# A change to a kernel

A Trainium2 kernel in raw Bass for eight cores. Each change is traced through the code before it is run; then its result is given, and at the end why.

## The inputs

From the reference program:

~~~python
D_MODEL = 1024
BATCH = 1
SEQ = 512
DEPTH = 1
MEM_LEN = 256
MLA_HEADS = 8
MLA_NOPE_DIM = 64
MLA_ROPE_DIM = 32
MLA_V_DIM = 64
MLA_Q_LORA = 384
MLA_KV_LORA = 256
FOX_HEADS = 8
FOX_HEAD_DIM = 64
MEM_HEADS = 4
MEM_HEAD_DIM = 128
N_BRANCHES = 3
D_FF = 2816
BLOCK_Q = 128
ROPE_THETA = 10000.0
LN_EPS = 1e-5
RMS_EPS = 1e-6
DEEPNORM_ALPHA = (2.0 * DEPTH) ** 0.25
DEEPNORM_BETA = (8.0 * DEPTH) ** -0.25
MLA_W = MLA_HEADS * MLA_V_DIM
FOX_W = FOX_HEADS * FOX_HEAD_DIM
MEM_W = MEM_HEADS * MEM_HEAD_DIM
IN_COLS = MLA_Q_LORA + MLA_KV_LORA + MLA_ROPE_DIM + 3 * FOX_W + FOX_HEADS + MEM_W + N_BRANCHES * D_MODEL
kernel_name = "hybrid_mla_fox_memxattn_macaron_deepnorm"
_drawn_inputs = setup_inputs
def setup_inputs(seed: int = 0) -> dict:
    key = jax.random.key(seed)
    ks = jax.random.split(key, 32)
    L = DEPTH
    def nrm(k, shape, scale):
        return jax.random.normal(k, shape, jnp.float32) * scale
    x = nrm(ks[0], (BATCH, SEQ, D_MODEL), 1.0)
    mem = nrm(ks[1], (BATCH, MEM_LEN, D_MODEL), 1.0)
    start = jax.random.randint(ks[2], (BATCH, 1), 0, 1024, dtype=jnp.int32)
    positions = (start + jnp.arange(SEQ, dtype=jnp.int32)[None, :]).astype(jnp.int32)
    return {
        "x": x,
        "mem": mem,
        "positions": positions,
        "ln1_g": 1.0 + nrm(ks[3], (L, D_MODEL), 0.02),
        "ln1_b": nrm(ks[4], (L, D_MODEL), 0.02),
        "ffn1_w_in": nrm(ks[5], (L, D_MODEL, 2 * D_FF), D_MODEL ** -0.5),
        "ffn1_w_down": nrm(ks[6], (L, D_FF, D_MODEL), D_FF ** -0.5 * DEEPNORM_BETA),
        "w_in": nrm(ks[7], (L, D_MODEL, IN_COLS), D_MODEL ** -0.5),
        "b_gate": nrm(ks[8], (L, N_BRANCHES * D_MODEL), 0.01),
        "mla_q_norm": 1.0 + nrm(ks[9], (L, MLA_Q_LORA), 0.02),
        "mla_w_uq": nrm(ks[10], (L, MLA_Q_LORA, MLA_HEADS * (MLA_NOPE_DIM + MLA_ROPE_DIM)), MLA_Q_LORA ** -0.5),
        "mla_kv_norm": 1.0 + nrm(ks[11], (L, MLA_KV_LORA), 0.02),
        "mla_w_ukv": nrm(ks[12], (L, MLA_KV_LORA, MLA_HEADS * (MLA_NOPE_DIM + MLA_V_DIM)), MLA_KV_LORA ** -0.5),
        "fox_b_f": 2.0 + nrm(ks[13], (L, FOX_HEADS), 0.5),
        "mem_w_kv": nrm(ks[14], (L, D_MODEL, 2 * MEM_W), D_MODEL ** -0.5),
        "w_br_mla": nrm(ks[15], (L, MLA_W, D_MODEL), MLA_W ** -0.5),
        "w_br_fox": nrm(ks[16], (L, FOX_W, D_MODEL), FOX_W ** -0.5),
        "w_br_mem": nrm(ks[17], (L, MEM_W, D_MODEL), MEM_W ** -0.5),
        "w_out": nrm(ks[18], (L, D_MODEL, D_MODEL), D_MODEL ** -0.5 * DEEPNORM_BETA),
        "ln2_g": 1.0 + nrm(ks[19], (L, D_MODEL), 0.02),
        "ln2_b": nrm(ks[20], (L, D_MODEL), 0.02),
        "ffn2_w_in": nrm(ks[21], (L, D_MODEL, 2 * D_FF), D_MODEL ** -0.5),
        "ffn2_w_down": nrm(ks[22], (L, D_FF, D_MODEL), D_FF ** -0.5 * DEEPNORM_BETA),
        "ln3_g": 1.0 + nrm(ks[23], (L, D_MODEL), 0.02),
        "ln3_b": nrm(ks[24], (L, D_MODEL), 0.02),
    }
def setup_inputs(seed=0):
    import zlib
    import numpy as np
    out = dict(_drawn_inputs(seed))
    spreads = {}
    factors = {'ln1_g': 2.942,
     'b_gate': 34.779,
     'mla_q_norm': 8.0,
     'mla_kv_norm': 8.0,
     'fox_b_f': 3.046,
     'ln2_g': 2.806,
     'ln2_b': 2.919,
     'ln3_g': 8.443,
     'ln3_b': 8.278}
    for name, (base, spread) in spreads.items():
        noise = np.random.default_rng([zlib.crc32(name.encode()), seed]).standard_normal(out[name].shape)
        drawn = base * np.exp(spread * noise) if base else spread * noise
        out[name] = __import__('jax').numpy.asarray(drawn.astype(out[name].dtype))
    for name, factor in factors.items():
        out[name] = (out[name] * factor).astype(out[name].dtype)
    return out
~~~

## The kernel

This version passes the check below. Parts that the changes do not touch are left out, as marked.

~~~python
from contextlib import ExitStack
import numpy as np
import concourse.bass as bass
from concourse import mybir
F32 = mybir.dt.float32
F32R = mybir.dt.float32r
I32 = mybir.dt.int32
ALU = mybir.AluOpType
ACT = mybir.ActivationFunctionType
AX = mybir.AxisListType
CORES = 8
P = 128
S, D, M = 512, 1024, 256
OWN = S // CORES
KD = D // P
NT = S // P
FF = 2816
NF = FF // P
HEADS, MEM_HEADS = 8, 4
NOPE, ROPE, DV = 64, 32, 64
QK_MLA = NOPE + ROPE
QL, KVL = 384, 256
KQ, KKV = QL // P, KVL // P
FOX_W = 512
ALPHA = 2.0 ** 0.25
LN_EPS, RMS_EPS = 1e-5, 1e-6
NEG = -1e30
NB = 512
CONSTS = 3 * P + OWN + 8
COLUMN_HALVES = [slice(0, NB // 2), slice(NB // 2, NB)]
LOW, HIGH = slice(0, OWN), slice(OWN, P)
C_CQ = 0
C_CKV = QL
C_KPE = QL + KVL
C_FQ = C_KPE + ROPE
C_FK = C_FQ + FOX_W
C_FV = C_FK + FOX_W
C_FLOG = C_FV + FOX_W
C_MQ = C_FLOG + HEADS
C_GATE = C_MQ + 512
UP2_HALF = FF // 2
UP2_CHUNKS = [min(NB, UP2_HALF - j) for j in range(0, UP2_HALF, NB)]
GATE_ORDER = (2, 0, 1)
RING = 4
PAIRS = [("mem", 0), ("mem", 1)] + [("mla", p) for p in range(4)] + [("fox", p) for p in range(4)]
STEPS = ["cq", "mq", "turn2", "g0_0", "mqF", "turn3", "g0_1", "fq", "ckv0", "cqF", "ckv1", "ssq", "fqF", "kf", "ssk", "L0", "uq", "L1",
         "g1_0", "T0", "uqF", "V0", "T1", "g1_1", "V1", "uK0", "uK1", "uK2", "uK3", "uV0", "uV1", "uV2", "uV3",
         "L2", "g2_0", "T2", "L3", "fk0", "V2", "T3", "L4", "g2_1", "V3", "T4", "L5", "fk1", "V4", "T5", "br0",
         "V5", "fk2", "fk3", "fv_0", "L6", "fv_1", "T6", "L7", "fv_2", "L8", "T7", "fv_3", "L9", "V6", "T8", "br1",
         "T9", "V7", "V8", "V9", "br2"]
PREPARE = {"turn3": "ckv1", "ckv0": "kf", "T0": "uK0", "uV3": "fk0", "L4": "fk1", "L5": "fk2", "T5": "fk3", "fk2": "fv_0", "fk3": "fv_1",
           "L6": "fv_2", "L7": "fv_3"}
STEP_BLOCKS = {"cq": 4, "mq": 4, "ckv0": 1, "ckv1": 1, "kf": 1, "fq": 4, "uq": KQ, "uK0": KKV}
STEP_BLOCKS |= {f"fk{j}": 1 for j in range(4)} | {f"fv_{j}": 1 for j in range(4)} | {f"br{i}": 4 for i in range(3)}
STEP_BLOCKS |= {f"g{i}_{h}": 4 for i in range(3) for h in range(2)}
BLOCK_ORDER = ([("up1", 2 * NF), ("dn1", NF), ("mk", 4), ("mv", 4)]
               + [(st, STEP_BLOCKS[st]) for st in STEPS if st in STEP_BLOCKS] + [("out", KD)]
               + [(f"{ab}{j}", KD) for j in range(len(UP2_CHUNKS)) for ab in "ab"] + [("dn2", NF)])
B, BLOCKS = {}, 0
for _name, _count in BLOCK_ORDER:
    B[_name] = BLOCKS
    BLOCKS += _count
COUNT = dict(BLOCK_ORDER)
def blocks_of(name):
    return range(B[name], B[name] + COUNT[name])
MEM_AFTER = 4
FROM, USED, USES = [], {}, {}
def use(name, blocks):
    USED[name], USES[name] = len(FROM), len(blocks)
    FROM.extend(blocks)
for _f in range(NF):
    use(f"up{_f}", [B["up1"] + 2 * _f, B["up1"] + 2 * _f + 1])
# ... lines 73 to 79 left out
def uses_of(name):
    return range(USED[name], USED[name] + USES[name])
def last_of(name):
    return USED[name] + USES[name] - 1
WIDTH = {}
# ... lines 85 to 87 left out
SPLIT = [n for name in USED for n in uses_of(name)
         if name in ("dn1", "uK0", "kf") or name[:3] in ("ckv", "fv_") or name[:2] in ("up", "mk", "mv", "fk")]
GROUPS = []
# ... lines 91 to 100 left out
BANK = {g: i % 4 for i, g in enumerate(GROUPS)}
BY_VECTOR = {g for g in GROUPS if g in ("cqF", "fv3") or g[:2] in ("uV", "br") or g[0] in "gb"}
def ordinals(names):
    return {g: i + 1 for i, g in enumerate(names)}
EMPTIED = (ordinals([g for g in GROUPS if g in BY_VECTOR])
           | ordinals([g for g in GROUPS if g not in BY_VECTOR and g not in ("out", "dn2")]))
NO_BLOCK = ordinals([g for g in GROUPS if g in ("cqF", "mqF", "ssq", "ssk", "fqF", "uqF")
                     or g[:2] == "uK" or g in ("uV0", "uV1", "uV2", "fv0", "fv1", "fv2")])
def shape_constants():
# ... lines 110 to 113 left out
    c[:, 2 * P + OWN:3 * P + OWN] = 0.5 * np.tile(np.eye(OWN), (2, 2))
# ... lines 115 to 125 left out
def causal_constants(core):
    token = (np.arange(S) + OWN * core) % S
    query = OWN * core + np.arange(P) % OWN
    mask = np.where(token[None, :] <= query[:, None], 0.0, NEG).astype(np.float32)
    seen = (token < OWN * (core + 1)).astype(np.float32)
    return mask, seen
def layer_program(nc, xT, x, memT, positions, weights, consts, mask_in, seen_in, ones_in, gate_bias, q_norm, kv_norm,
                  forget_bias, ln1_g, ln1_b, ln2_g, ln2_b, ln3_g, ln3_b, out):
    with ExitStack() as ctx:
        base = (nc.sbuf_base + 31) // 32 * 32
        limit = nc.sbuf_usable_end
        ctx.enter_context(nc.sbuf_tensor("arena", [P, (limit - base - 64) // 4], F32))
        def at(name, shape, dt, kb):
            size = 4
            for s in shape[1:]:
                size *= s
            offset = int(kb * 1024)
            assert base + offset + size <= limit, (name, base + offset + size, limit)
            return nc.alloc_sbuf_tensor_at(name, shape, dt, offset=base + offset)
        h = at("h", [P, NF, S], F32, 32)
        xstage = at("xstage", [P, KD, S], F32, 32)
# ... lines 147 to 151 left out
        xhi = at("xhi", [P, KD, S], F32R, 80)
        xlo = at("xlo", [P, KD, S], F32R, 96)
# ... lines 154 to 156 left out
        X = at("X", [P, NT, D], F32, 80)
# ... lines 158 to 220 left out
        x3 = at("x3", [P, NB], F32, 144)
        mT = at("merged_turned", [P, KD, OWN], F32, 148)
        x2T = at("x2_turned", [P, KD, OWN], F32, 150)
        hT = at("hidden_turned", [P, NF, OWN], F32, 32)
        ua = at("ua", [P, 2, NB], F32, 38)
        hid = at("hid", [P, 2, NB], F32, 42)
        raw_at = {f"s{i}": 183.75 + 4 * i for i in range(6)} | {f"r{i}": 16 + 4 * i for i in range(4)}
        raw_at |= {f"q{i}": 4 * ((i + 2) % 4) for i in range(4)} | {f"e{i}": 159 + 4 * i for i in range(6)}
        raw_at |= {f"x{i}": 48 + 4 * i for i in range(8)} | {f"a{i}": 84 + 4 * i for i in range(6)}
        raw_at |= {f"m{i}": 140 + 4 * i for i in range(2)} | {f"p{i}": 114 + 4 * i for i in range(2)}
        raw_at |= {f"k{i}": 40 + 4 * i for i in range(2)} | {"v0": 122, "u0": 128}
        RAW = {k: at(f"raw_{k}", [P, 1024], F32, o) for k, o in raw_at.items()}
        LO = {k: at(f"wlo_{k}", [P, 1024], F32R, o) for k, o in raw_at.items()}
        HI = [at(f"whi_{i}", [P, 1024], F32R, o) for i, o in enumerate((0, 4, 8, 12, 116, 120, 124))]
        K_FREE, V_FREE = USED["cq"] + 1, USED["cq"] + 15
        A_FIRST, K_LAST = USED["cq"] + 24, USED["g1_0"]
        E_FREE, A_FREE, X_FREE, P_FREE = USED["uK0"] + 24, USED["uK0"] + 34, USED["fv_3"] + 24, USED["a2"]
        def named(letter, count, first=0):
            return [f"{letter}{i}" for i in range(first, count)]
        def raw_places(n):
            places = named("s", 6) + named("r", 4)
            if n < USED["cq"] or n >= E_FREE:
                places += named("e", 6)
            elif n < USED["ckv0"]:
                places += named("e", 4)
            if K_FREE <= n < K_LAST:
# ... lines 247 to 261 left out
            if n >= A_FREE:
                places += named("a", 6)
            for j in range(4):
                if n >= X_FREE + 2 * j:
                    places += [f"x{j}", f"x{4 + j}"]
            if n >= X_FREE + 8:
                places += named("q", 4, 2)
            return places
        def oldest(choice, taken, since):
            last = {c: max([m for m, p in taken.items() if p == c and m >= since(c)], default=-1) for c in choice}
            best = min(choice, key=lambda c: last[c])
            return best, last[best]
        FIRST = 4
        again = {"e": E_FREE, "a": A_FREE}
        raw_place, raw_before, raw_lap = {}, {}, {}
        for n in range(len(FROM)):
            raw_place[n], raw_before[n] = oldest(raw_places(n), raw_place,
                                                 lambda c: again.get(c[0], 0) if n >= USED["uK0"] else 0)
            raw_lap[n] = sum(raw_place[m] == raw_place[n] for m in range(FIRST, n + 1))
        hi_place, hi_before = {}, {}
        for n in SPLIT:
            if n < FIRST - 1:
                hi_place[n], hi_before[n] = 4 + n, -1
            else:
                hi_place[n], hi_before[n] = oldest(range(4 if n < USED["cq"] else 2), hi_place, lambda c: 0)
        ps = ctx.enter_context(nc.psum_tensor("ps", [P, 8, NB], F32))
        def sem(name):
            return ctx.enter_context(nc.semaphore(name))
        w_raw = {c: sem(f"w_raw_{c}") for c in RAW}
        w_hi, w_lo_pool, w_lo_vec, w_used = sem("w_hi"), sem("w_lo_pool"), sem("w_lo_vec"), sem("w_used")
        x_in = [sem(f"x_in{k}") for k in range(KD)]
        xt_in = [sem(f"xt_in{t}") for t in range(NT)]
        c_in, k_in, mem_in = sem("c_in"), sem("k_in"), sem("mem_in")
        ln1_in, ln2_in, ln3_in = sem("ln1_in"), sem("ln2_in"), sem("ln3_in")
        tab_in, f_rows, y_out = sem("tab_in"), sem("f_rows"), sem("y_out")
        gb_in = [sem(f"gb_in{i}") for i in range(3)]
        x_hi, x_lo, zeroed = sem("x_hi"), sem("x_lo"), sem("zeroed")
        first_in = [sem(f"first_in{i}") for i in range(4 * FIRST)]
        first_hi, first_lo = sem("first_hi"), sem("first_lo")
        silu_done, h_done, hs_hi, hs_lo = sem("silu_done"), sem("h_done"), sem("hs_hi"), sem("hs_lo")
        mT_hi, mT_lo = sem("mT_hi"), sem("mT_lo")
        y_done, ln_v, ln_sd = sem("y_done"), sem("ln_v"), sem("ln_sd")
        t_done, t_hi, t_lo = sem("t_done"), sem("t_hi"), sem("t_lo")
        mem_ev = sem("mem_ev")
        grp_done, ev_act, ev_vec = sem("grp_done"), sem("ev_act"), sem("ev_vec")
        rms_v, cq_n = sem("rms_v"), sem("cq_n")
        ck_v, ck_n, ck_hi, ck_lo = sem("ck_v"), sem("ck_n"), sem("ck_hi"), sem("ck_lo")
        tab_v, tab_s, fg_s, fg_v, rot = (sem(n) for n in ("tab_v", "tab_s", "fg_s", "fg_v", "rot"))
        k_rope = sem("k_rope")
        s_done, masked, mx_done, ex_done = sem("s_done"), sem("masked"), sem("mx_done"), sem("ex_done")
# ... lines 312 to 319 left out
        low_by_pool = {n: n < USED["cq"] for n in SPLIT}
        lows = {n: sum(low_by_pool[m] == low_by_pool[n] for m in SPLIT[FIRST:] if m <= n) for n in SPLIT[FIRST:]}
        highs = ordinals(SPLIT[FIRST:])
        def wait_raw(eng, n):
            eng.wait_ge(w_raw[raw_place[n]], 16 * raw_lap[n])
        def wait_low(eng, n):
            eng.wait_ge(w_lo_pool if low_by_pool[n] else w_lo_vec, lows[n])
        def wait_group(eng, g):
            if g in NO_BLOCK:
                eng.wait_ge(grp_done, NO_BLOCK[g])
            else:
                name = {"uV3": "uK0", "fv3": "fv_3"}.get(g, g + "_1" if g[0] == "g" else g)
                eng.wait_ge(w_used, last_of(name) + 1)
        def wait_emptied(eng, g):
            if g == "out":
                eng.wait_ge(n2_v, 5)
            else:
                eng.wait_ge(ev_vec if g in BY_VECTOR else ev_act, EMPTIED[g])
        def raw_of(n):
            return RAW[raw_place[n]][:, 0:WIDTH.get(n, 1024)]
        def parts_of(n):
            return HI[hi_place[n]], LO[raw_place[n]]
        def pieces_after(k):
            first = {0: 0, 1: FIRST, 3: 2 * FIRST, 5: 3 * FIRST}
            return range(first[k], first[k] + FIRST) if k in first else ()
        def piece_columns(i):
            return slice(i // FIRST * 256, (i // FIRST + 1) * 256)
        def piece_of(place, i):
            return place[raw_place[i % FIRST]][:, piece_columns(i)]
        def turned(t):
            return ps[:, 2 * t:2 * t + 2, :].rearrange("p a (k m) -> p (a k) m", m=P)
        def pair_keys(kind):
            return M if kind == "mem" else S
        VALUES_BANK = {len(PAIRS) - 3: 5, len(PAIRS) - 1: 4}
        def values_bank(a):
            return VALUES_BANK.get(a, 7)
        blk = ctx.enter_context(nc.Block())
        @blk.sync
        def _(sp):
            def load(n):
                if n == K_FREE:
                    sp.wait_ge(hs_lo, 8)
                    sp.dma_start(lng[:], ln1_g.partition_broadcast(P)).then_inc(ln1_in, 16)
                    sp.dma_start(lnb[:], ln1_b.partition_broadcast(P)).then_inc(ln1_in, 16)
                elif n == V_FREE:
                    sp.wait_ge(w_used, last_of("dn1") + 1)
                elif n == A_FIRST:
                    sp.wait_ge(t_done, NT)
                elif n == E_FREE:
                    sp.wait_ge(pv_done, 2)
                    wait_emptied(sp, "uV3")
                    sp.wait_ge(rot, 8)
                    sp.wait_ge(f_rows, 16 * 4)
                    sp.wait_ge(k_rope, 16)
                elif n == A_FREE:
                    sp.wait_ge(pv_done, 6)
                elif n in range(X_FREE, X_FREE + 8, 2):
                    sp.wait_ge(w_used, USED["fv_0"] + (n - X_FREE) // 2 + 1)
                elif n == X_FREE + 8:
                    sp.wait_ge(w_used, last_of("fv_3") + 1)
                elif n == P_FREE:
                    sp.wait_ge(pv_done, len(PAIRS))
                if raw_before[n] >= 0:
                    sp.wait_ge(w_used, raw_before[n] + 1)
                sp.dma_start(raw_of(n), weights[FROM[n], :, 0:WIDTH.get(n, 1024)]).then_inc(w_raw[raw_place[n]], 16)
            xk = xT.rearrange("(k p) n -> k p n", p=P)
            for k in range(KD):
                sp.dma_start(xstage[:, k, :], xk[k]).then_inc(x_in[k], 16)
                for i in pieces_after(k) if k else ():
                    sp.dma_start(piece_of(RAW, i), weights[FROM[i % FIRST], :, piece_columns(i)]).then_inc(first_in[i], 16)
            for n in range(FIRST, 9):
                load(n)
            sp.dma_start(cst[:], consts).then_inc(c_in, 16)
            sp.dma_start(mask[:], mask_in).then_inc(k_in, 16)
            with nc.allow_non_contiguous_dma(reason="small per-feature parameters"):
                sp.dma_start(params[:, 0:KQ], q_norm.rearrange("(c p) -> p c", p=P)).then_inc(k_in, 16)
                sp.dma_start(params[:, KQ:KQ + KKV], kv_norm.rearrange("(c p) -> p c", p=P)).then_inc(k_in, 16)
                sp.dma_start(params[0:HEADS, 5:6], forget_bias.rearrange("(p a) -> p a", a=1)).then_inc(k_in, 16)
            sp.dma_start(seen[0:HEADS, :], seen_in.partition_broadcast(HEADS)).then_inc(tab_in, 16)
            for n in range(9, USED["up7"]):
                load(n)
                if n == 16:
                    sp.wait_ge(w_used, FIRST)
                    sp.dma_start(pos[NOPE:QK_MLA, :], positions.partition_broadcast(ROPE)).then_inc(tab_in, 16)
                if n == 13:
# ... lines 405 to 408 left out
            for t in range(NT):
                sp.dma_start(X[:, t, :], x[t * P:(t + 1) * P, :]).then_inc(xt_in[t], 16)
            for n in range(USED["dn1"] + 14, len(FROM)):
                load(n)
            sp.wait_ge(n3_v, 8)
# ... lines 414 to 416 left out
        def _(pool):
            nc.gpsimd.memset(zeros[:], 0.0).then_inc(zeroed, 1)
            for n in SPLIT[FIRST:]:
                if low_by_pool[n]:
                    pool.wait_ge(w_hi, highs[n])
                    nc.gpsimd.tensor_tensor(parts_of(n)[1][:], RAW[raw_place[n]][:], parts_of(n)[0][:].bitcast(F32),
                                            ALU.subtract).then_inc(w_lo_pool, 1)
            def by_halves(dst, src, s):
                for half, rows in enumerate((LOW, HIGH)):
                    pool.dma_start(dst[rows, :], src[half * NB:(half + 1) * NB].partition_broadcast(OWN)).then_inc(s, 16)
            pool.wait_ge(w_used, USED["dn1"])
            for i, br in enumerate(GATE_ORDER):
                if i == 2:
                    pool.wait_ge(w_used, last_of("dn1") + 1)
# ... lines 431 to 448 left out
        def _(act):
            upto = [FIRST]
            def high(n):
                wait_raw(act, n)
                if hi_before[n] >= 0:
                    act.wait_ge(w_used, hi_before[n] + 1)
                nc.scalar.activation(parts_of(n)[0][:], RAW[raw_place[n]][:], ACT.Copy).then_inc(w_hi, 1)
            def highs_through(n):
                while upto[0] < len(SPLIT) and SPLIT[upto[0]] <= n:
                    high(SPLIT[upto[0]])
                    upto[0] += 1
            def highs_after(n, stop=BLOCKS):
                while upto[0] < len(SPLIT) and SPLIT[upto[0]] < stop and hi_before[SPLIT[upto[0]]] <= n:
                    high(SPLIT[upto[0]])
                    upto[0] += 1
            def copy(dst, src, scale=None):
                if scale is None:
                    return nc.scalar.activation(dst, src, ACT.Copy)
                return nc.scalar.activation(dst, src, ACT.Copy, scale=scale)
            def load_table(func):
                nc.scalar.activation(unused, small[:, 2:3], func)
            R = slice(NOPE, QK_MLA)
            def hidden_part(f):
                act.wait_ge(h_done, f + 1)
                if f >= RING:
                    act.wait_ge(w_used, USED["dn1"] + f - RING + 1)
                copy(hhi[:, f % RING, :], h[:, f, :]).then_inc(hs_hi, 1)
            for i in range(FIRST):
                act.dma_start(piece_of(RAW, i), weights[FROM[i % FIRST], :, piece_columns(i)]).then_inc(first_in[i], 16)
            act.wait_ge(zeroed, 1)
            nc.scalar.activation(unused, zeros[:, 0:1], ACT.Silu)
            for k in range(KD):
                act.wait_ge(x_in[k], 16)
                copy(xhi[:, k, :], xstage[:, k, :]).then_inc(x_hi, 1)
                for i in pieces_after(k):
                    act.wait_ge(first_in[i], 16)
                    copy(HI[hi_place[i % FIRST]][:, piece_columns(i)], piece_of(RAW, i)).then_inc(first_hi, 1)
            highs_through(FIRST + 1)
            def mem_empty(dst, src, name):
                act.wait_ge(w_used, USED[name] + 1)
                copy(dst, src).then_inc(mem_ev, 1)
            for f in range(NF):
                na = USED[f"up{f}"]
                if f == NF - 1:
                    for g in range(RING):
                        hidden_part(g)
                act.wait_ge(w_used, na + 1)
                if f >= 2:
                    act.wait_ge(h_done, f - 1)
                nc.scalar.activation(silu[:, f % 2, :], ps[:, 2 * (f % 2), :], ACT.Silu).then_inc(silu_done, 1)
                highs_after(na + 1, USED["cq"])
                if f == MEM_AFTER - 1:
                    act.wait_ge(mem_in, 16)
                    copy(mThi[:], memstage[:]).then_inc(mT_hi, 1)
                elif MEM_AFTER < f <= MEM_AFTER + 4:
                    j = f - MEM_AFTER - 1
# ... lines 505 to 521 left out
            def deviation(q, src_sem, count, done):
                act.wait_ge(src_sem, count)
                nc.scalar.activation(rstd[0:q, 0:1], mvar[0:q, 1:2], ACT.Sqrt, bias=small[0:q, 2:3]).then_inc(done, 1)
            def turn_high(t):
                act.wait_ge(t_done, t + 1)
                if t == 0:
                    copy(xq[:], turned(0)[:, :, LOW])
                copy(x1hi[:, :, t * P:(t + 1) * P], turned(t)).then_inc(t_hi, 1)
            deviation(P, ln_v, 3, ln_sd)
            deviation(P, ln_v, 9, ln_sd)
# ... lines 532 to 534 left out
            def empty(g, dst, src, scale=None):
                wait_group(act, g)
                copy(dst, src, scale).then_inc(ev_act, 1)
            def gate_tanh(i):
                wait_emptied(act, f"g{i}")
                nc.scalar.activation(gates[:, i, :], gates[:, i, :], ACT.Tanh, scale=0.5).then_inc(gate_t, 1)
            for st in STEPS:
# ... lines 542 to 556 left out
                elif st == "kf":
                    wait_group(act, st)
                    act.wait_ge(k_in, 16 * 4)
                    nc.scalar.activation(kf[0:HEADS, :], ps[0:HEADS, bank, :], ACT.Identity,
                                         bias=params[0:HEADS, 5:6]).then_inc(fg_s, 1)
                    copy(kf[R, :], ps[R, bank, :]).then_inc(ev_act, 1)
                elif st == "ssq":
                    wait_group(act, st)
# ... lines 565 to 577 left out
                elif st[:2] == "fk":
                    j = int(st[2])
                    wait_group(act, st)
                    copy(Kfox[0:DV, 2 * j, :], ps[LOW, bank, :])
                    copy(Kfox[0:DV, 2 * j + 1, :], ps[HIGH, bank, :]).then_inc(ev_act, 1)
                    if j < 3:
                        gate_tanh(j)
                elif st == "uq":
                    empty(st, uq_sb[:], ps[:, bank, 0:HEADS * QK_MLA // 2])
                    act.wait_ge(ck_n, KKV)
                    copy(ckhi[:], craw[:]).then_inc(ck_hi, 1)
                elif st == "uqF":
                    empty(st, Qmla[0:QK_MLA, :, :].rearrange("p (b i) q -> p i b q", b=2),
                          ps[0:QK_MLA, bank, :].rearrange("p (i b q) -> p i b q", b=2, q=OWN), float(QK_MLA) ** -0.5)
                elif st[:2] == "uK":
                    p = int(st[2])
                    wait_group(act, st)
                    copy(Kmla[0:NOPE, 2 * p, :], ps[LOW, bank, :])
                    copy(Kmla[0:NOPE, 2 * p + 1, :], ps[HIGH, bank, :]).then_inc(ev_act, 1)
                elif st[:3] == "fv_":
                    if st == "fv_3":
                        for t in range(NT - 1):
                            empty(f"fv{t}", Vfox[:, t, :], ps[:, BANK[f"fv{t}"], :])
                elif st == "uV1":
                    act.wait_ge(t_done, NT)
                    copy(own[HIGH, :], X[LOW, 0, NB:D]).then_inc(own_moved, 1)
                elif st[0] == "L":
                    a = int(st[1:])
# ... lines 606 to 613 left out
                elif st[0] == "T":
# ... lines 615 to 618 left out
                    n = pair_keys(PAIRS[a][0])
                    copy(probT[:, a % 2, 0:n], ps[:, 6, 0:n]).then_inc(pt_ev, 1)
                elif st[0] == "V":
                    a = int(st[1:])
# ... lines 623 to 627 left out
                    else:
                        copy(oT[kind][:, p, :], ps[:, values_bank(a), 0:OWN]).then_inc(o_ev, 1)
                if st in PREPARE:
                    highs_through(last_of(PREPARE[st]))
            load_table(ACT.Sqrt)
            act.wait_ge(mt_done, 1)
            copy(mT[:, 0:4, :], ps[:, 4, 0:4 * OWN].rearrange("p (k q) -> p k q", q=OWN), 0.5).then_inc(mt_act, 1)
            def deviation_of_halves(v, done):
                act.wait_ge(v, 4)
                nc.scalar.activation(rstd[:, 0:1], var, ACT.Sqrt, bias=small[:, 2:3]).then_inc(done, 1)
            deviation_of_halves(n2_v, n2_sd)
            act.wait_ge(x2_done, 1)
            copy(x2T[:, 0:4, :], ps[:, 5, 0:4 * OWN].rearrange("p (k q) -> p k q", q=OWN)).then_inc(x2_act, 1)
            def hidden_turned(j):
                w = UP2_CHUNKS[j]
                act.wait_ge(ht_done, j + 1)
                copy(hT[:, 8 * j:8 * j + w // OWN, :],
                     ps[:, 4 + j % 2, 0:w].rearrange("p (f q) -> p f q", q=OWN)).then_inc(ht_ev, 1)
# ... lines 646 to 658 left out
        def _(dve):
            upto = [FIRST]
            def low(n):
                if not low_by_pool[n]:
                    dve.wait_ge(w_hi, highs[n])
                    nc.vector.tensor_tensor(parts_of(n)[1][:], RAW[raw_place[n]][:], parts_of(n)[0][:].bitcast(F32),
                                            ALU.subtract).then_inc(w_lo_vec, 1)
            def lows_through(n):
                while upto[0] < len(SPLIT) and SPLIT[upto[0]] <= n:
                    low(SPLIT[upto[0]])
                    upto[0] += 1
            def rest(dst, src, hi):
                return nc.vector.tensor_tensor(dst, src, hi.bitcast(F32), ALU.subtract)
            R = slice(NOPE, QK_MLA)
            def hidden_rest(f):
                dve.wait_ge(hs_hi, f + 1)
                rest(hlo[:, f % RING, :], h[:, f, :], hhi[:, f % RING, :]).then_inc(hs_lo, 1)
            def rotary_angles():
                dve.wait_ge(tab_in, 32)
# ... lines 678 to 684 left out
                magic = float(1.5 * 2 ** 23)
                nc.vector.tensor_scalar(angle[R, :], pos[R, :], small[R, 0:1], None, ALU.mult).then_inc(tab_v, 1)
                dve.wait_ge(tab_v, 1)
                nc.vector.tensor_scalar(turns[R, :], angle[R, :], 0.5 / np.pi, magic, ALU.mult, ALU.add).then_inc(tab_v, 1)
                dve.wait_ge(tab_v, 2)
                nc.vector.tensor_scalar(turns[R, :], turns[R, :], magic, None, ALU.subtract).then_inc(tab_v, 1)
                for n, c in enumerate(parts):
                    dve.wait_ge(tab_v, 3 + n)
                    nc.vector.scalar_tensor_tensor(angle[R, :], turns[R, :], -c, angle[R, :], ALU.mult,
                                                   ALU.add).then_inc(tab_v, 1)
                dve.wait_ge(tab_v, 7)
                nc.vector.tensor_scalar(angle[R, :], angle[R, :], 3.1415925, -3.1415925, ALU.min, ALU.max).then_inc(tab_v, 1)
            for k in range(KD):
                dve.wait_ge(x_hi, k + 1)
                rest(xlo[:, k, :], xstage[:, k, :], xhi[:, k, :]).then_inc(x_lo, 1)
                for i in pieces_after(k):
                    dve.wait_ge(first_hi, i + 1)
                    rest(piece_of(LO, i), piece_of(RAW, i),
                         HI[hi_place[i % FIRST]][:, piece_columns(i)]).then_inc(first_lo, 1)
            for f in range(NF):
                if f == MEM_AFTER:
                    dve.wait_ge(mT_hi, 1)
                    rest(mTlo[:], memstage[:], mThi[:]).then_inc(mT_lo, 1)
                if f == 10:
                    rotary_angles()
                if f == NF - 1:
                    for g in range(RING):
                        hidden_rest(g)
                dve.wait_ge(silu_done, f + 1)
                dve.wait_ge(w_used, USED[f"up{f}"] + 2)
                nc.vector.scalar_tensor_tensor(h[:, f, :], silu[:, f % 2, :], 0.5, ps[:, 2 * (f % 2) + 1, :],
# ... lines 716 to 718 left out
            def norm(t):
                r = res[:, t % 2, :]
                y = ps[:, 2 * t:2 * t + 2, :].rearrange("p a n -> p (a n)")
                if t < NT - 1:
                    dve.wait_ge(y_done, t + 1)
                else:
                    dve.wait_ge(w_used, last_of("dn1") + 1)
                dve.wait_ge(xt_in[t], 16)
# ... lines 727 to 740 left out
            def turn_low(t):
                dve.wait_ge(t_hi, t + 1)
                rest(x1lo[:, :, t * P:(t + 1) * P], turned(t), x1hi[:, :, t * P:(t + 1) * P]).then_inc(t_lo, 1)
            norm(0); norm(1); turn_low(0); turn_low(1)
            norm(2); norm(3); turn_low(2); turn_low(3)
            dve.wait_ge(k_in, 16 * 4)
            swap = [(k + ROPE // 2) % ROPE for k in range(ROPE)]
            def rotate(v, t, sin, cos, first):
                if first:
                    dve.wait_ge(rot, first)
                nc.vector.stream_shuffle(t, v, swap).then_inc(rot, 1)
                dve.wait_ge(rot, first + 1)
                nc.vector.tensor_tensor(t, t, sin, ALU.mult).then_inc(rot, 1)
                nc.vector.tensor_tensor(v, v, cos, ALU.mult).then_inc(rot, 1)
                dve.wait_ge(rot, first + 3)
                nc.vector.tensor_tensor(v, v, t, ALU.add).then_inc(rot, 1)
            H8 = slice(0, HEADS)
            for st in STEPS:
# ... lines 759 to 786 left out
                elif st == "g1_0":
                    dve.wait_ge(ck_hi, 1)
                    rest(cklo[:], craw[:], ckhi[:]).then_inc(ck_lo, 1)
                elif st == "V1":
                    dve.wait_ge(tab_s, 3)
# ... lines 792 to 824 left out
                elif st[:2] == "br":
# ... lines 826 to 833 left out
                    for part, cols in enumerate([slice(0, NB)] if i < 2 else COLUMN_HALVES):
                        nc.vector.scalar_tensor_tensor(dst[:, cols], gates[:, i, cols], 1.0, ps[:, bank, cols], ALU.add,
                                                       ALU.mult).then_inc(mg_v if i == 2 and part == 0 else ev_vec, 1)
                    if i == 1:
                        wait_emptied(dve, st)
# ... lines 839 to 888 left out
            nc.vector.scalar_tensor_tensor(res3_lo[:], x2[:], ALPHA, res3_hi[:].bitcast(F32), ALU.mult,
                                           ALU.subtract).then_inc(res3_v, 1)
            for j, w in enumerate(UP2_CHUNKS):
                if j >= 2:
                    dve.wait_ge(ht_done, j - 1)
# ... lines 894 to 899 left out
        def _(pe):
            mm = nc.tensor.matmul
            def weights_of(t, width):
                return t[:, 0:(1024 // width) * width].rearrange("p (k m) -> p k m", m=width)
            def passes(a, b):
                return ((a[0], b[0]), (a[0], b[1]), (a[1], b[0]))
            def feature_part(n, k, bank, xs, width=S):
                for i, (w, xp) in enumerate(passes(parts_of(n), xs)):
                    ins = mm(ps[:, bank, 0:width], weights_of(w, P)[:, k, :], xp[:, k, :],
                             start=k == 0 and i == 0, stop=k == KD - 1 and i == 2)
                return ins
            def feature_block(n, bank, xs, width=S):
                wait_low(pe, n)
                for k in range(KD):
                    ins = feature_part(n, k, bank, xs, width)
                ins.then_inc(w_used, 1)
            def own_columns(ns, lhs, width, bank, k0=0, chunks=None, fresh=True):
                for i, n in enumerate(ns):
                    wait_raw(pe, n)
                    k = k0 + i
                    for half, rows in enumerate((LOW, HIGH)):
                        ins = mm(ps[rows, bank, 0:width], lhs[:, k, :], raw_of(n)[:, half * width:(half + 1) * width],
                                 start=fresh and k == 0, stop=k == (chunks or len(ns)) - 1)
                    ins.then_inc(w_used, 1)
            def own_chunks(ns, lhs, width, bank):
                for i, n in enumerate(ns):
                    wait_raw(pe, n)
                    for half, rows in enumerate((LOW, HIGH)):
                        ins = mm(ps[rows, bank, 0:width], lhs[:, 2 * i + half, :],
                                 raw_of(n)[:, half * width:(half + 1) * width],
                                 start=i == 0, stop=i == len(ns) - 1)
                    ins.then_inc(w_used, 1)
            pe.wait_ge(zeroed, 1)
            for _ in range(5):
                mm(ps[:, 7, 0:M], zeros[:, 0:P], zeros[:], start=True, stop=True)
            for k in range(KD):
                pe.wait_ge(x_lo, k + 1)
                for n in range(FIRST):
                    if k % 2 == 0:
                        pe.wait_ge(first_lo, FIRST * (k // 2) + n + 1)
                    ins = feature_part(n, k, n, (xhi, xlo))
                    if k == KD - 1:
                        ins.then_inc(w_used, 1)
            def memory_keys(j):
                pe.wait_ge(mT_lo, 1)
                if j >= 2:
                    pe.wait_ge(mem_ev, j - 1)
                feature_block(USED[f"mk{j}"], 4 + j % 2, (mThi, mTlo), M)
            def memory_values(j):
                n = USED[f"mv{j}"]
                wait_low(pe, n)
                for k in range(2):
                    for kb in range(2):
                        for i, (mp, w) in enumerate(passes((mThi, mTlo), parts_of(n))):
                            ins = mm(ps[:, 6 + kb, :], mp[:, 2 * j + k, kb * P:(kb + 1) * P], weights_of(w, NB)[:, k, :],
                                     start=j == 0 and k == 0 and i == 0, stop=j == 3 and k == 1 and i == 2)
                ins.then_inc(w_used, 1)
            for f in range(FIRST // 2, NF):
                if f >= 2:
                    pe.wait_ge(h_done, f - 1)
                for ab in range(2):
                    feature_block(USED[f"up{f}"] + ab, 2 * (f % 2) + ab, (xhi, xlo))
                if MEM_AFTER <= f < MEM_AFTER + 4:
                    memory_keys(f - MEM_AFTER)
                elif MEM_AFTER + 4 <= f < MEM_AFTER + 8:
                    memory_values(f - MEM_AFTER - 4)
            def token_block(n, f, t, start, stop):
                for i, (hp, w) in enumerate(passes((hhi, hlo), parts_of(n))):
                    for half in range(2):
                        ins = mm(ps[:, 2 * t + half, :], hp[:, f % RING, t * P:(t + 1) * P],
                                 w[:, half * NB:(half + 1) * NB], start=start and i == 0, stop=stop and i == 2)
                return ins
            def turn_tile(t):
                pe.wait_ge(ln_v, 6 * (t + 1))
                for k in range(KD):
                    ins = nc.tensor.transpose(ps[:, 2 * t + k // 4, (k % 4) * P:(k % 4 + 1) * P],
                                              X[:, t, k * P:(k + 1) * P], ident)
                ins.then_inc(t_done, 1)
# ... lines 978 to 1001 left out
            def folds(src, size, count, bank):
                for i in range(count):
                    half = i % 2 if size is None else 0
                    if size is None:
                        o = ps[64 * half:64 * half + 64, bank, (i // 2) * OWN:(i // 2 + 1) * OWN]
                        cols = slice(64 * i, 64 * i + 64)
                    else:
                        o = ps[0:size, bank, i * OWN:(i + 1) * OWN]
                        cols = slice(size * i, size * i + size)
                    ins = mm(o, src[:, cols], stacked, start=True, stop=True)
                ins.then_inc(grp_done, 1)
            def free_bank(g):
                i = GROUPS.index(g)
                if i in (0, 2):
                    pe.wait_ge(t_lo, 1 + i // 2)
                if i >= 4:
                    wait_emptied(pe, GROUPS[i - 4])
            kinds = {"mem": (Qmem, mk), "mla": (Qmla, Kmla), "fox": (Qfox, Kfox)}
            rows_of = {"mem": P, "mla": QK_MLA, "fox": DV + 2}
            for st in STEPS:
# ... lines 1022 to 1132 left out
                elif st[0] == "V":
# ... lines 1134 to 1136 left out
                    if a in VALUES_BANK:
                        pe.wait_ge(ex_done, len(PAIRS))
                    else:
                        before = [b for b in range(a) if values_bank(b) == 7]
# ... lines 1141 to 1164 left out
                    ins.then_inc(pv_done, 1)
            pe.wait_ge(o_ev, len(PAIRS))
            pe.wait_ge(pt_ev, len(PAIRS))
            free_bank("out")
            pe.wait_ge(alpha_v, 2)
# ... lines 1170 to 1184 left out
            def average_moments(v, mean):
                pe.wait_ge(v, 2)
                mm(ps[:, 6, 0:2], halves_mean, mvar, start=True, stop=True)
                mm(ps[:, 6, 2:3], halves_off[:], mvar[:, 0:1], start=True, stop=True).then_inc(mean, 1)
            average_moments(n2_v, n2_mean)
            pe.wait_ge(o_ev, len(PAIRS))
            for half in range(2):
                pe.wait_ge(n2_v, 7 + half)
# ... lines 1193 to 1196 left out
            def turn_hidden(j):
                wait_emptied(pe, f"b{j}")
                if j >= 2:
                    pe.wait_ge(ht_ev, j - 1)
                for i in range(UP2_CHUNKS[j] // P):
                    cols = slice(i * P, (i + 1) * P)
                    ins = nc.tensor.transpose(ps[:, 4 + j % 2, cols], hid[:, j % 2, cols], ident)
                ins.then_inc(ht_done, 1)
# ... lines 1205 to 1224 left out
def weight_blocks(ffn1_w_in, ffn1_w_down, w_in, mla_w_uq, mla_w_ukv, mem_w_kv, w_br_mla, w_br_fox, w_br_mem,
                  w_out, ffn2_w_in, ffn2_w_down):
    blocks = np.zeros((BLOCKS, P, 1024), np.float32)
    def columns(n, w, c, width=P, chunks=KD, at=0):
        dst = blocks[n].reshape(P, chunks, 1024 // chunks)
        dst[:, :, at:at + width] = w[:, c:c + width].reshape(chunks, P, width).transpose(1, 0, 2)
    def row_chunks(name, w, c, width):
        per = 1024 // width
        for i, n in enumerate(blocks_of(name)):
            rows = w[i * per * P:(i + 1) * per * P, c:c + width]
            blocks[n, :, 0:per * width] = rows.reshape(per, P, width).transpose(1, 0, 2).reshape(P, per * width)
# ... lines 1236 to 1260 left out
    def turned_rows(w, half):
        return np.concatenate([w[h * half + c:h * half + c + P] for c in range(0, half, P) for h in range(2)])
# ... lines 1263 to 1265 left out
        for ab, first in (("a", 0), ("b", FF)):
# ... lines 1267 to 1272 left out
def build_program():
    nc = bass.Bass("TRN2", target_bir_lowering=False)
    def given(name, shape, dt=F32):
        return nc.dram_tensor(name, shape, dt, kind="ExternalInput").ap()
    layer_program(
        nc, given("xT", (D, S)), given("x", (S, D)), given("memT", (D, M)), given("positions", (S,), I32),
        given("weights", (BLOCKS, P, 1024)), given("consts", (P, CONSTS)), given("mask", (P, S)),
        given("seen", (S,)), given("ones", (HEADS, S)), given("gate_bias", (3 * D,)), given("q_norm", (QL,)),
        given("kv_norm", (KVL,)),
        given("forget_bias", (HEADS,)), *[given(f"ln{i}_{p}", (D,)) for i in (1, 2, 3) for p in "gb"],
        nc.dram_tensor("out", (OWN, D), F32, kind="ExternalOutput").ap())
    return nc
# ... lines 1285 to 1288 left out
    def one(a):
        return np.ascontiguousarray(np.asarray(a)[0])
# ... lines 1291 to 1302 left out
        first = OWN * core
# ... lines 1304 to 1310 left out
~~~

## The check

Each version is built for the chip and then run in the instruction-level simulator with its race detector on. The run must end, and the outputs must be finite and agree with the reference within bounds. A version can fail by a data race, a semaphore race, a deadlock, NaN or inf, wrong values, a read of memory that it has not written, or a refusal by the build. The simulator fills memory that was never written with NaN and refuses most reads of bytes that still belong to an earlier tile.

## Change 1, to the kernel above

~~~diff
--- before.py
+++ after.py
@@ -42,6 +42,8 @@
 UP2_CHUNKS = [min(NB, UP2_HALF - j) for j in range(0, UP2_HALF, NB)]
 GATE_ORDER = (2, 0, 1)
 RING = 4
+FIRST = 4
+CHUNKS = [(0, 1), (1, 2), (2, 4), (4, 6), (6, 8)]
 PAIRS = [("mem", 0), ("mem", 1)] + [("mla", p) for p in range(4)] + [("fox", p) for p in range(4)]
 STEPS = ["cq", "mq", "turn2", "g0_0", "mqF", "turn3", "g0_1", "fq", "ckv0", "cqF", "ckv1", "ssq", "fqF", "kf", "ssk", "L0", "uq", "L1",
          "g1_0", "T0", "uqF", "V0", "T1", "g1_1", "V1", "uK0", "uK1", "uK2", "uK3", "uV0", "uV1", "uV2", "uV3",
@@ -231,7 +233,10 @@
         raw_at |= {f"k{i}": 40 + 4 * i for i in range(2)} | {"v0": 122, "u0": 128}
         RAW = {k: at(f"raw_{k}", [P, 1024], F32, o) for k, o in raw_at.items()}
         LO = {k: at(f"wlo_{k}", [P, 1024], F32R, o) for k, o in raw_at.items()}
-        HI = [at(f"whi_{i}", [P, 1024], F32R, o) for i, o in enumerate((0, 4, 8, 12, 116, 120, 124))]
+        HI = [at(f"whi_{i}", [P, 1024], F32R, o) for i, o in enumerate((0, 4, 8, 12))]
+        RAW_FIRST = at("raw_first", [P, FIRST, 1024], F32, raw_at["s0"])
+        LO_FIRST = at("wlo_first", [P, FIRST, 1024], F32R, raw_at["s0"])
+        HI_FIRST = at("whi_first", [P, FIRST, 1024], F32R, 112)
         K_FREE, V_FREE = USED["cq"] + 1, USED["cq"] + 15
         A_FIRST, K_LAST = USED["cq"] + 24, USED["g1_0"]
         E_FREE, A_FREE, X_FREE, P_FREE = USED["uK0"] + 24, USED["uK0"] + 34, USED["fv_3"] + 24, USED["a2"]
@@ -271,7 +276,6 @@
             last = {c: max([m for m, p in taken.items() if p == c and m >= since(c)], default=-1) for c in choice}
             best = min(choice, key=lambda c: last[c])
             return best, last[best]
-        FIRST = 4
         again = {"e": E_FREE, "a": A_FREE}
         raw_place, raw_before, raw_lap = {}, {}, {}
         for n in range(len(FROM)):
@@ -280,23 +284,21 @@
             raw_lap[n] = sum(raw_place[m] == raw_place[n] for m in range(FIRST, n + 1))
         hi_place, hi_before = {}, {}
         for n in SPLIT:
-            if n < FIRST - 1:
-                hi_place[n], hi_before[n] = 4 + n, -1
-            else:
+            if n >= FIRST:
                 hi_place[n], hi_before[n] = oldest(range(4 if n < USED["cq"] else 2), hi_place, lambda c: 0)
         ps = ctx.enter_context(nc.psum_tensor("ps", [P, 8, NB], F32))
         def sem(name):
             return ctx.enter_context(nc.semaphore(name))
         w_raw = {c: sem(f"w_raw_{c}") for c in RAW}
         w_hi, w_lo_pool, w_lo_vec, w_used = sem("w_hi"), sem("w_lo_pool"), sem("w_lo_vec"), sem("w_used")
-        x_in = [sem(f"x_in{k}") for k in range(KD)]
+        x_in = [sem(f"x_in{i}") for i in range(len(CHUNKS))]
         xt_in = [sem(f"xt_in{t}") for t in range(NT)]
         c_in, k_in, mem_in = sem("c_in"), sem("k_in"), sem("mem_in")
         ln1_in, ln2_in, ln3_in = sem("ln1_in"), sem("ln2_in"), sem("ln3_in")
         tab_in, f_rows, y_out = sem("tab_in"), sem("f_rows"), sem("y_out")
         gb_in = [sem(f"gb_in{i}") for i in range(3)]
         x_hi, x_lo, zeroed = sem("x_hi"), sem("x_lo"), sem("zeroed")
-        first_in = [sem(f"first_in{i}") for i in range(4 * FIRST)]
+        first_in = [sem(f"first_in{i}") for i in range(len(CHUNKS))]
         first_hi, first_lo = sem("first_hi"), sem("first_lo")
         silu_done, h_done, hs_hi, hs_lo = sem("silu_done"), sem("h_done"), sem("hs_hi"), sem("hs_lo")
         mT_hi, mT_lo = sem("mT_hi"), sem("mT_lo")
@@ -338,14 +340,13 @@
         def raw_of(n):
             return RAW[raw_place[n]][:, 0:WIDTH.get(n, 1024)]
         def parts_of(n):
+            if n < FIRST:
+                return HI_FIRST[:, n, :], LO_FIRST[:, n, :]
             return HI[hi_place[n]], LO[raw_place[n]]
-        def pieces_after(k):
-            first = {0: 0, 1: FIRST, 3: 2 * FIRST, 5: 3 * FIRST}
-            return range(first[k], first[k] + FIRST) if k in first else ()
-        def piece_columns(i):
-            return slice(i // FIRST * 256, (i // FIRST + 1) * 256)
-        def piece_of(place, i):
-            return place[raw_place[i % FIRST]][:, piece_columns(i)]
+        def first_blocks(eng, i):
+            cols = slice(CHUNKS[i][0] * P, CHUNKS[i][1] * P)
+            eng.dma_start(RAW_FIRST[:, :, cols], weights[0:FIRST, :, cols].rearrange("n p c -> p n c")
+                          ).then_inc(first_in[i], 16)
         def turned(t):
             return ps[:, 2 * t:2 * t + 2, :].rearrange("p a (k m) -> p (a k) m", m=P)
         def pair_keys(kind):
@@ -382,11 +383,11 @@
                 if raw_before[n] >= 0:
                     sp.wait_ge(w_used, raw_before[n] + 1)
                 sp.dma_start(raw_of(n), weights[FROM[n], :, 0:WIDTH.get(n, 1024)]).then_inc(w_raw[raw_place[n]], 16)
-            xk = xT.rearrange("(k p) n -> k p n", p=P)
-            for k in range(KD):
-                sp.dma_start(xstage[:, k, :], xk[k]).then_inc(x_in[k], 16)
-                for i in pieces_after(k) if k else ():
-                    sp.dma_start(piece_of(RAW, i), weights[FROM[i % FIRST], :, piece_columns(i)]).then_inc(first_in[i], 16)
+            xk = xT.rearrange("(k p) n -> p k n", p=P)
+            for i, (k, k_end) in enumerate(CHUNKS):
+                sp.dma_start(xstage[:, k:k_end, :], xk[:, k:k_end, :]).then_inc(x_in[i], 16)
+                if i >= 2:
+                    first_blocks(sp, i)
             for n in range(FIRST, 9):
                 load(n)
             sp.dma_start(cst[:], consts).then_inc(c_in, 16)
@@ -473,16 +474,16 @@
                 if f >= RING:
                     act.wait_ge(w_used, USED["dn1"] + f - RING + 1)
                 copy(hhi[:, f % RING, :], h[:, f, :]).then_inc(hs_hi, 1)
-            for i in range(FIRST):
-                act.dma_start(piece_of(RAW, i), weights[FROM[i % FIRST], :, piece_columns(i)]).then_inc(first_in[i], 16)
+            for i in range(2):
+                first_blocks(act, i)
             act.wait_ge(zeroed, 1)
             nc.scalar.activation(unused, zeros[:, 0:1], ACT.Silu)
-            for k in range(KD):
-                act.wait_ge(x_in[k], 16)
-                copy(xhi[:, k, :], xstage[:, k, :]).then_inc(x_hi, 1)
-                for i in pieces_after(k):
-                    act.wait_ge(first_in[i], 16)
-                    copy(HI[hi_place[i % FIRST]][:, piece_columns(i)], piece_of(RAW, i)).then_inc(first_hi, 1)
+            for i, (k, k_end) in enumerate(CHUNKS):
+                cols = slice(k * P, k_end * P)
+                act.wait_ge(x_in[i], 16)
+                copy(xhi[:, k:k_end, :], xstage[:, k:k_end, :]).then_inc(x_hi, 1)
+                act.wait_ge(first_in[i], 16)
+                copy(HI_FIRST[:, :, cols], RAW_FIRST[:, :, cols]).then_inc(first_hi, 1)
             highs_through(FIRST + 1)
             def mem_empty(dst, src, name):
                 act.wait_ge(w_used, USED[name] + 1)
@@ -694,13 +695,12 @@
                                                    ALU.add).then_inc(tab_v, 1)
                 dve.wait_ge(tab_v, 7)
                 nc.vector.tensor_scalar(angle[R, :], angle[R, :], 3.1415925, -3.1415925, ALU.min, ALU.max).then_inc(tab_v, 1)
-            for k in range(KD):
-                dve.wait_ge(x_hi, k + 1)
-                rest(xlo[:, k, :], xstage[:, k, :], xhi[:, k, :]).then_inc(x_lo, 1)
-                for i in pieces_after(k):
-                    dve.wait_ge(first_hi, i + 1)
-                    rest(piece_of(LO, i), piece_of(RAW, i),
-                         HI[hi_place[i % FIRST]][:, piece_columns(i)]).then_inc(first_lo, 1)
+            for i, (k, k_end) in enumerate(CHUNKS):
+                cols = slice(k * P, k_end * P)
+                dve.wait_ge(x_hi, i + 1)
+                rest(xlo[:, k:k_end, :], xstage[:, k:k_end, :], xhi[:, k:k_end, :]).then_inc(x_lo, 1)
+                dve.wait_ge(first_hi, i + 1)
+                rest(LO_FIRST[:, :, cols], RAW_FIRST[:, :, cols], HI_FIRST[:, :, cols]).then_inc(first_lo, 1)
             for f in range(NF):
                 if f == MEM_AFTER:
                     dve.wait_ge(mT_hi, 1)
@@ -930,15 +930,15 @@
                                  start=i == 0, stop=i == len(ns) - 1)
                     ins.then_inc(w_used, 1)
             pe.wait_ge(zeroed, 1)
-            for _ in range(5):
+            for _ in range(6):
                 mm(ps[:, 7, 0:M], zeros[:, 0:P], zeros[:], start=True, stop=True)
-            for k in range(KD):
-                pe.wait_ge(x_lo, k + 1)
+            for i, (k, k_end) in enumerate(CHUNKS):
+                pe.wait_ge(x_lo, i + 1)
+                pe.wait_ge(first_lo, i + 1)
                 for n in range(FIRST):
-                    if k % 2 == 0:
-                        pe.wait_ge(first_lo, FIRST * (k // 2) + n + 1)
-                    ins = feature_part(n, k, n, (xhi, xlo))
-                    if k == KD - 1:
+                    for kk in range(k, k_end):
+                        ins = feature_part(n, kk, n, (xhi, xlo))
+                    if k_end == KD:
                         ins.then_inc(w_used, 1)
             def memory_keys(j):
                 pe.wait_ge(mT_lo, 1)
~~~

### Trace

1. The diff, hunk by hunk.
- Module level: adds `FIRST = 4` and `CHUNKS`, five ranges over the eight k chunks.
- Buffers: `HI` shrinks from seven tiles to four (KB 0, 4, 8, 12). New: `RAW_FIRST` and `LO_FIRST` at `raw_at["s0"]`, and `HI_FIRST` at KB 112, each `[P, 4, 1024]`.
- The local `FIRST` goes; `hi_place` exists only for n >= 4.
- Semaphores: `x_in` goes from 8 to 5, `first_in` from 16 to 5.
- `parts_of` branches for n < 4; the piece helpers become `first_blocks`.
- SP: xT loads per chunk, with weight chunks 2 to 4.
- ACT: weight chunks 0 and 1, then two copies per chunk.
- DVE: two subtractions per chunk.
- PE: six warm-up matmuls in bank 7, then the chunk loop over banks 0 to 3.

2. Are the new names legal Python? The local assignment of `FIRST` is gone, so every use reads the module's 4, and the nested functions see it. `CHUNKS` does not collide with `UP2_CHUNKS` or with the parameter `chunks`. `parts_of(n)` now returns `HI_FIRST[:, n, :]`, an access pattern `[P, 1024]`. `weights_of` slices it as `t[:, 0:1024]` and rearranges it to (k, m), which works on such a pattern. `high` and `low`, which use `parts_of(n)[0][:]`, start at `upto = [FIRST]`, and pool starts at `SPLIT[FIRST:]`.

3. Does `weights[0:FIRST]` name the right blocks? `BLOCK_ORDER` begins with "up1", so B["up1"] = 0. `use(f"up{_f}", ...)` gives FROM[0..3] = 0, 1, 2, 3. The right four blocks are loaded.

4. Does `RAW_FIRST` match s0..s3? `raw_at` puts s_i at 183.75 + 4i, so s0..s3 cover 183.75 to 199.75 KB, which is the 16 KB of `[P, 4, 1024]` fp32. `raw_places` begins with `named("s", 6)`, and `oldest` takes the first unused one, so n = 0..3 own s0..s3. The later loader of s0 has raw_before 0 and waits `w_used >= 1`.

5. DMA shapes. `xk` is now [p, k, n], sliced to [128, 1 or 2, 512]; the target `xstage[:, k:k_end, :]` has that shape. Weight chunk 0 has cols 0:128, source [p, 4, 128] and target [128, 4, 128]; chunk 4 has cols 768:1024, width 256. Partitions lie in dim 0 on the SBUF side and inner runs are contiguous. Chunk widths 1+1+2+2+2 = 8 cover all k, so every byte of both stages is written.

6. Semaphore counts, first trip. ACT issues `first_in[0]` and `first_in[1]`, SP issues 2, 3, 4: five increments of 16, each on its own semaphore. SP issues `x_in[0..4]`. ACT trip 0 waits `x_in[0]` 16, copies xhi k=0 and increments x_hi to 1; it waits `first_in[0]`, copies HI_FIRST 0:128 and increments first_hi to 1. DVE waits x_hi 1 and first_hi 1 and raises x_lo and first_lo to 1. PE waits both at 1.
Middle trip, i = 2: k 2..3, cols 256:512; all counts become 3. Last trip, i = 4: k 6..7, cols 768:1024; all become 5, and PE asks for 5. ACT issues its two DMAs before any wait, so no cycle is formed. DVE's `first_lo` increments are in its strict FIFO order.

7. Does the in-place subtraction harm? `rest(LO_FIRST..., RAW_FIRST..., HI_FIRST...)` writes the bytes of its first input. Source and destination have the same address element by element. VectorE `tensor_tensor` has no 2-port mode (the Trainium skill, VectorE: DVE Perf Modes), so the half-split hazard for overlapping operands does not arise. ACT reads RAW_FIRST before first_hi, and DVE writes after waiting for it. Both SBUF inputs start at partition 0.

8. PSUM. Each n accumulates in bank n: `start=k == 0 and i == 0` fires only at kk=0, pass 0, and `stop` at kk=7. The groups sit in different banks, so one group's start clears no other's bits (the Trainium skill, PSUM). The order n outer, kk inner keeps every kk for its n once. For the last chunk `ins.then_inc(w_used, 1)` fires once for each n: w_used = 1, 2, 3, 4, as before. Bank 7 warm-ups touch no live data: `memory_values` uses it later on the same engine, and its first matmul there is n at kb=1 with `start` true as well.

9. Could a load overwrite s0 too early? The s0 reload waits w_used >= 1. That increment is on the last matmul of n = 0, after PE waited for first_lo 5, itself after first_hi 5. Every read and write of s0 is behind it. For s1 it is w_used 2, and so on.

10. The HI ring shift. Before, n=3 took HI[0], so n=4..6 took HI[1..3], and n=7 waited for block 3. Now n=4..7 take HI[0..3] with hi_before -1, and n=8 waits for block 4. For n >= 8, hi_before is n-4 in both. ACT: `highs_through(5)` does 4 and 5; after f=0 `highs_after(1)` does 6 and 7; after f=1 nothing; after f=2 (na=4) 8 and 9, waiting w_used 5 and 6. PE reaches 6 with block 5 after h_done >= 1, which DVE gives after f=0. At f=4, na=8, limit 9: up to 13, which covers mk0 (10) and up5 (11, 12). No starvation.

11. Overlays of HI[2] and HI[3] (q0, q1 at 8 and 12 KB). USED["cq"] = 44 + 8 + 22 = 74. The last users were 73 for HI[2] and 70 for HI[3]; they become 70 and 71. For HI[0] and HI[1] they are 72 and 73, and ckv blocks take these two with a computed hi_before. q0's guard had to cover 73 already. q1's guard is in left-out raw_places; the printed `V_FREE` wait for all of dn1 covers 71 if q1 opens behind it.

12. The bytes 112 to 116 KB, newly used early. `xlo` ends at 112, and 116 to 128 held the old HI[4..6]; HI_FIRST ends at 128. The declarations of hhi, hlo, silu, cst and mask are left out. The printed p0 at 114 is used only from P_FREE and v0 from V_FREE. Two ring buffers hhi and hlo of 8 KB each would fill 112 to 128, and they are written at f = 21, after the first blocks were used. No printed line places an early tile there, so nothing is settled further.

13. Changed totals of `x_hi` and `x_lo`: 8 becomes 5. Every printed wait on them is in the rewritten loops. Lines after `if n == 13` are left out; no printed wait asks for 8. `xstage` bytes are reused by h[:, 0..7] from DVE, after its own last read and after silu, which follows ACT's copies. `pos` still waits w_used >= FIRST.

14. Weighing. Counts, banks, block indices and reuse waits agree. The riskiest new access is the write of HI_FIRST at 112 to 116 KB, whose neighbours are not printed. The reuse of s0..s3 is closed by `sp.wait_ge(w_used, raw_before[n] + 1)`. The forecast is that the version passes, with the remaining doubt on that placement.

Verdict before the run: it passes the check (chance of passing: 80 in 100).

### Result

The version passed the check. It also gave the right result on a Trainium2 chip.

## Why change 1 passed

A near version read memory that it had not written, or went out of bounds:

~~~text
RuntimeError: Attempt to read data for sbuf tensor whi_4_211 (id: 175) accessed memory that's potentially conflicting with
  - whi_first_217 (line 146, 
~~~

From that version to this one:

~~~diff
--- before.py
+++ after.py
@@ -234,5 +234,5 @@
         RAW = {k: at(f"raw_{k}", [P, 1024], F32, o) for k, o in raw_at.items()}
         LO = {k: at(f"wlo_{k}", [P, 1024], F32R, o) for k, o in raw_at.items()}
-        HI = [at(f"whi_{i}", [P, 1024], F32R, o) for i, o in enumerate((0, 4, 8, 12, 112, 116, 120, 124))]
+        HI = [at(f"whi_{i}", [P, 1024], F32R, o) for i, o in enumerate((0, 4, 8, 12))]
         RAW_FIRST = at("raw_first", [P, FIRST, 1024], F32, raw_at["s0"])
         LO_FIRST = at("wlo_first", [P, FIRST, 1024], F32R, raw_at["s0"])
@@ -285,7 +285,5 @@
         hi_place, hi_before = {}, {}
         for n in SPLIT:
-            if n < FIRST:
-                hi_place[n], hi_before[n] = 4 + n, -1
-            else:
+            if n >= FIRST:
                 hi_place[n], hi_before[n] = oldest(range(4 if n < USED["cq"] else 2), hi_place, lambda c: 0)
         ps = ctx.enter_context(nc.psum_tensor("ps", [P, 8, NB], F32))
@@ -343,4 +341,6 @@
             return RAW[raw_place[n]][:, 0:WIDTH.get(n, 1024)]
         def parts_of(n):
+            if n < FIRST:
+                return HI_FIRST[:, n, :], LO_FIRST[:, n, :]
             return HI[hi_place[n]], LO[raw_place[n]]
         def first_blocks(eng, i):
~~~

The most fragile place is the name under which TensorE reads the first four blocks. The change writes their high parts through `copy(HI_FIRST[:, :, cols], RAW_FIRST[:, :, cols])` and their low parts through `rest(LO_FIRST[:, :, cols], ...)`. The reader, `feature_part`, gets its operands from `parts_of(n)`. The branch `if n < FIRST:` with `return HI_FIRST[:, n, :], LO_FIRST[:, n, :]` makes it read the tensors that were written.

The near version lacked that branch. It kept `hi_place[n], hi_before[n] = 4 + n, -1` and a list of eight `HI` tiles with one at 112 KB, where `HI_FIRST` also starts. So `parts_of(0)` gave `HI[4]`, named `whi_4`. The message names exactly this pair: a read of `whi_4_211` over bytes that belong to `whi_first_217`. The instruction is not named; likely it is the first matmul of block 0.

The rule comes from the check and the message: the simulator refuses most reads under one tensor of bytes last written under another that overlaps it. In the near version the addresses and layout agree (block n at 112 + 4n KB), so the values on a chip would likely be right (not run).

Reuse of the raw places s0..s3 is held by `sp.wait_ge(w_used, raw_before[n] + 1)`.

The trace in hindsight. The forecast was right. Step 2 quotes what the deciding branch returns, `HI_FIRST[:, n, :]`, but treats it as a legality question; no step asks whether the readers use the name under which `HI_FIRST` and `LO_FIRST` are written, so the real risk is only partly closed.

Step 10 is false in "For n >= 8, hi_before is n-4 in both". That holds only up to block 73. From `USED["cq"]` = 74 the choice is `range(2)`, and the first such split block waits on block 72 (71 before the change).

The block order in steps 10 and 11 leans on left-out `use` lines. The q1 guard in step 11 and the neighbours in step 12 rest on left-out placements. The passing run settles those doubts for the simulator, and the chip gave the right result.

To carry over. When a change writes blocks through a new combined tensor laid over old per-block tiles, follow every reader's accessor, here `parts_of`, and check that it returns the new tensor for those blocks, even where the addresses agree.
